# A change to a kernel

A Trainium2 kernel in raw Bass. Each change is traced through the code before it is run; then its result is given, and at the end why.

## The inputs

From the reference program:

~~~python
D_MODEL = 1024
BATCH = 1
SEQ = 256
DEPTH = 2
CHUNK = 64
N_A_LAYERS = max(1, DEPTH // 2)
N_B_LAYERS = DEPTH - N_A_LAYERS
N_HEADS = 16
HEAD_DIM = D_MODEL // N_HEADS
Q_BLOCK = 128
CONV_K = 31
N_EXPERTS = 16
N_GROUPS = 4
EXPERTS_PER_GROUP = N_EXPERTS // N_GROUPS
TOP_K = 2
D_EXPERT = D_MODEL
MOE_BLOCK = 256
ALPHA = (2.0 * DEPTH) ** 0.25
BETA = (8.0 * DEPTH) ** -0.25
LN_EPS = 1e-5
kernel_name = "yoco_conformer_fox_grouped_moe_deepnorm"
_drawn_inputs = setup_inputs
def setup_inputs(seed: int = 0) -> dict:
    key = jax.random.key(seed)
    ks = jax.random.split(key, 32)
    D, H, F, E = D_MODEL, N_HEADS, D_EXPERT, N_EXPERTS
    f32 = jnp.float32
    def nrm(i, shape, scale):
        return jax.random.normal(ks[i], shape, f32) * scale
    w_kvf = jnp.concatenate([
        nrm(20, (D, D), D ** -0.5),
        nrm(21, (D, D), BETA * D ** -0.5),
        nrm(22, (D, H), 0.1 * D ** -0.5)], axis=1)
    return {
        "x": nrm(0, (BATCH, SEQ, D), 1.0),
        "c": nrm(1, (BATCH, D), 1.0),
        "w_ada": nrm(2, (DEPTH, D, 6 * D), 0.1 * D ** -0.5),
        "b_ada": nrm(3, (DEPTH, 6 * D), 0.01),
        "ln_mix_g": 1.0 + nrm(4, (DEPTH, D), 0.02),
        "ln_mix_b": nrm(5, (DEPTH, D), 0.02),
        "ln_ffn_g": 1.0 + nrm(6, (DEPTH, D), 0.02),
        "ln_ffn_b": nrm(7, (DEPTH, D), 0.02),
        "w_pw1": nrm(8, (N_A_LAYERS, D, 2 * D), D ** -0.5),
        "b_pw1": nrm(9, (N_A_LAYERS, 2 * D), 0.01),
        "w_dw": nrm(10, (N_A_LAYERS, CONV_K, 1, D), CONV_K ** -0.5),
        "b_dw": nrm(11, (N_A_LAYERS, D), 0.01),
        "conv_ln_g": 1.0 + nrm(12, (N_A_LAYERS, D), 0.02),
        "conv_ln_b": nrm(13, (N_A_LAYERS, D), 0.02),
        "w_pw2": nrm(14, (N_A_LAYERS, D, D), BETA * D ** -0.5),
        "b_pw2": nrm(15, (N_A_LAYERS, D), 0.01),
        "w_ada_kv": nrm(16, (D, 2 * D), 0.1 * D ** -0.5),
        "b_ada_kv": nrm(17, (2 * D,), 0.01),
        "w_kvf": w_kvf,
        "b_f": 1.0 + 4.0 * jax.random.uniform(ks[23], (H,), f32),
        "w_q": nrm(24, (N_B_LAYERS, D, D), D ** -0.5),
        "w_o": nrm(25, (N_B_LAYERS, D, D), BETA * D ** -0.5),
        "router_w": nrm(26, (D, E), D ** -0.5),
        "router_b": nrm(27, (E,), 0.01),
        "w_gate": nrm(28, (DEPTH, E, D, F), D ** -0.5),
        "w_up": nrm(29, (DEPTH, E, D, F), D ** -0.5),
        "w_down": nrm(30, (DEPTH, E, F, D), BETA * F ** -0.5),
    }
def setup_inputs(seed=0):
    import zlib
    import numpy as np
    out = dict(_drawn_inputs(seed))
    spreads = {}
    factors = {'b_pw1': 3.617, 'conv_ln_g': 3.615, 'b_ada_kv': 4.046}
    for name, (base, spread) in spreads.items():
        noise = np.random.default_rng([zlib.crc32(name.encode()), seed]).standard_normal(out[name].shape)
        drawn = base * np.exp(spread * noise) if base else spread * noise
        out[name] = __import__('jax').numpy.asarray(drawn.astype(out[name].dtype))
    for name, factor in factors.items():
        out[name] = (out[name] * factor).astype(out[name].dtype)
    return out
~~~

## The kernel

This version passes the check below. Parts that the changes do not touch are left out, as marked.

~~~python
import collections
import math
from contextlib import ExitStack
import concourse.bass as bass
from concourse import mybir
F32 = mybir.dt.float32
I32 = mybir.dt.int32
ALU = mybir.AluOpType
ACT = mybir.ActivationFunctionType
AX = mybir.AxisListType
P = 128
BANK = 512
# ... lines 13 to 17 left out
def trunk_kernel(nc, x, c, w_ada, b_ada, ln_mix_g, ln_mix_b, ln_ffn_g, ln_ffn_b,
# ... lines 19 to 21 left out
    DEPTH, E, D, F = w_gate.shape
    SEQ = x.shape[1]
    TAPS = w_dw.shape[1]
    HEADS = b_f.shape[0]
    HD = D // HEADS
    GROUPS, PER = 4, 4
    TT = SEQ // P
    KD = D // P
    KH = KD // 2
# ... lines 31 to 33 left out
    assert (D, F, TT, HD, E, DEPTH) == (1024, 1024, 2, 64, GROUPS * PER, 2)
    QUART = D // STRIPS
    NC = QUART // P
# ... lines 37 to 42 stand in the diff
    SHIFTED = SEQ + 4 * (FOURS - 1)
    ADA_G = 4
    L_ADA0_G0 = 0
    L_PW1 = L_ADA0_G0 + ADA_G
    L_ADA0_G1 = L_PW1 + 4
    L_PW2 = L_ADA0_G1 + ADA_G
    L_ADA0_G2 = L_PW2 + 2
    L_ADAKV = L_ADA0_G2 + ADA_G
    L_MOE0 = L_ADAKV + ADA_G
    L_ADA1_G1 = L_MOE0 + 6 * E
    L_WK = L_ADA1_G1 + ADA_G
    L_WV = L_WK + 2
    L_ADA1_G0 = L_WV + 2
    L_WQ = L_ADA1_G0 + ADA_G
    L_WO = L_WQ + 2
    L_ADA1_G2 = L_WO + 2
    L_MOE1 = L_ADA1_G2 + ADA_G
# ... lines 60 to 62 left out
    BY_VECTOR = range(L_ADA1_G0, L_ADA1_G0 + ADA_G)
    home, earlier, due, opens = [], [], [], {}
# ... lines 65 to 76 left out
        earlier.append(None if i in opens else last_in.get(s))
# ... lines 78 to 104 left out
    with ctx:
        def sb(name, shape, dt=F32):
            return ctx.enter_context(nc.sbuf_tensor(name, shape, dt))
        def sem(name):
            return ctx.enter_context(nc.semaphore(name))
# ... lines 110 to 112 left out
        xs = sb("xs", [P, TT, D])
        hs = sb("hs", [P, TT, D])
        work = sb("work", [P, 7168 + KD * SEQ])
        hT = work[:, 7168:7168 + KD * SEQ].rearrange("p (k t) -> p k t", k=KD)
        rows = sb("rows", [P, BANK])
        colv = sb("colv", [P, KD, NROWS])
        cact = sb("cact", [P, KD])
# ... lines 120 to 123 left out
        ident = sb("ident", [P, P])
        before = sb("before", [P, P])
# ... lines 126 to 128 left out
        lncol = sb("lncol", [P, 8, KD])
        rescol = sb("rescol", [P, 4, KD])
        row_or_one = sb("row_or_one", [P, P])
        warm = sb("warm", [P, 1])
# ... lines 133 to 140 left out
        negm = sb("negm", [P, TT])
        stats = sb("stats", [P, TT, STRIPS, 6])
        mv = sb("mv", [P, TT, 2])
        rstd = sb("rstd", [P, TT])
# ... lines 145 to 206 left out
        rT = xs[:, :, :].rearrange("p t d -> p (t d)").rearrange("p (k t) -> p k t", k=KD)
# ... lines 208 to 214 left out
        PS = ctx.enter_context(nc.psum_tensor("PS", [P, 8, BANK], F32))
        B_GATE, B_UP, B_Y, B_M = 4, 5, 6, 7
# ... lines 217 to 234 left out
        rT_ready = sem("rT_ready")
# ... lines 236 to 255 left out
        n_half = sem("n_half")
        XT_begun = sem("XT_begun")
        x_kept = sem("x_kept")
        ada_done = sem("ada_done")
        ada_added = sem("ada_added")
        spread = sem("spread")
# ... lines 262 to 268 stand in the diff
        conv_summed = sem("conv_summed")
        conv_stacked = sem("conv_stacked")
        mean_done = sem("mean_done")
# ... lines 272 to 356 left out
        def by_chunk(a):
            return a.rearrange("s (h p k) -> s h k p", h=2, k=KH)
        def sums_chunks(t, h):
            tile = PS[:, 2 * h:2 * h + 2, QUART * t:QUART * (t + 1)]
            return tile.rearrange("s b (p k) -> s b p k", k=KH)
        def hs_chunks(t, h):
            tile = hs[:, t, h * HALF:(h + 1) * HALF]
            return tile.rearrange("s (k b p) -> s b p k", b=2, k=KH)
        def chunks(tile, t):
            return tile[:, t, :].rearrange("s (h k p) -> s h k p", h=2, k=KH)
        def stacks(i):
            tile = hflat[:, i * D:(i + 1) * D] if i < 2 else colrows
            return tile.rearrange("p (g m c) -> p g m c", g=4, c=32)
# ... lines 370 to 376 stand in the diff
        block = ctx.enter_context(nc.Block())
        @block.sync
        def _(sp):
            def load(index, source):
                if index in opens:
                    sp.wait_ge(logits_parted, 2 * opens[index] + 2)
                elif earlier[index] is not None:
# ... lines 384 to 407 left out
            sp.dma_start(cact[:, :], c.rearrange("o (p k) -> (o p) k", p=P)).then_inc(c_in, 16)
# ... lines 409 to 424 left out
        def _(pool):
            pool.memset(rows[:, :], 0.0).then_inc(rows_zeroed, 1)
            pool.wait_ge(rows_zeroed, 1)
            pool.memset(rows[ONE_ROW:ONE_ROW + 1, :], 1.0).then_inc(rows_zeroed, 1)
            pool.wait_ge(rows_zeroed, 2)
            pool.memset(ident[:, :], 0.0).then_inc(consts, 1)
# ... lines 431 to 458 left out
            pool.tensor_copy(row_or_one[:, :], ident[:, :]).then_inc(consts, 1)
# ... lines 460 to 462 left out
            for s in range(4):
                pool.tensor_copy(lane[32 * s:32 * s + 32, :], ident[32 * s:32 * s + 32, 32 * s:32 * s + 32]).then_inc(consts, 1)
# ... lines 465 to 467 left out
            pool.wait_ge(h_turned, 4)
# ... lines 469 to 483 left out
            def affine(to, gain, offset, scale, shift):
                pool.tensor_tensor(acol[:, to, 0, :], lncol[:, gain, :], mcol[:, scale[0], scale[1], :], ALU.mult).then_inc(acol_part, 1)
                pool.tensor_tensor(acol[:, to, 1, :], lncol[:, offset, :], mcol[:, scale[0], scale[1], :], ALU.mult).then_inc(acol_part, 1)
# ... lines 487 to 506 left out
            affine(OF_KV, FFN_G, FFN_B, (ROW_KV, 1), (ROW_KV, 0))
# ... lines 508 to 513 left out
        def _(act):
            def load_rows(row, src):
                act.dma_start(rows[row:row + src.shape[0], :], src).then_inc(rows_in, 16)
            for t in range(TT):
                act.dma_start(xs[:, t, :], x[0, t * P:(t + 1) * P, :]).then_inc(x_in, 16)
            act.wait_ge(c_in, 16)
            act.activation(cact[:, :], cact[:, :], ACT.Silu).then_inc(c_acted, 1)
            act.wait_ge(rows_zeroed, 2)
            for l in range(DEPTH):
# ... lines 523 to 529 stand in the diff
            for r in range(4):
                act.dma_start(brow[32 * r:32 * r + 1, :], b_pw2).then_inc(brow_in, 16)
            act.wait_ge(c_acted, 1)
            act.activation(warm[:, :], cact[:, 0:1], ACT.Sigmoid)
            turned = [0]
            def copy_hT(scale, shift, ready=None):
                if ready is not None:
                    act.wait_ge(acol_ready, ready)
                for b in (0, 2):
                    act.wait_ge(h_turned, 4 * turned[0] + b + 1)
# ... lines 540 to 546 stand in the diff
                cols[0] += 1
                act.wait_ge(col_done, cols[0])
                n = end - first
                act.activation(mcol[:, first:end, :, :].rearrange("p r v k -> p (r v k)").rearrange("p (r q j) -> p j q r", q=4, j=4),
                               PS[:, bank, 0:16 * n].rearrange("p (j q r) -> p j q r", j=4, q=4), ACT.Copy).then_inc(col_copied, 1)
            def keep_g2(l):
                act.wait_ge(g2_spread, l + 1)
                act.activation(g2b, PS[:, (7, 6)[l], BANK - QUART:BANK], ACT.Copy).then_inc(g2_kept, 1)
            norms = [0]
            def layer_norm_root(*columns_of):
                l, of_moe = divmod(norms[0] // TT, 2)
                if not of_moe:
                    act.wait_ge(y_ready, l + 1)
                    for t in range(TT):
                        act.activation(hs[:, t, :], PS[:, 2 * t:2 * t + 2, :].rearrange("p b n -> p (b n)"),
                                       ACT.Copy).then_inc(y_read, 1)
                for t in range(TT):
                    act.wait_ge(ln_var, norms[0] + 1)
                    act.activation(rstd[:, t:t + 1], mv[:, t, 1:2], ACT.Sqrt, bias=eps[:, 0:1]).then_inc(ln_sd, 1)
                    norms[0] += 1
                if norms[0] < 2 * TT * DEPTH:
# ... lines 568 to 591 stand in the diff
                def hidden_of(n, j):
                    act.wait_ge(gate_done, n)
                    act.activation(hh, gate_ps, ACT.Silu).then_inc(sil_ready, 1)
                    take_x(n + 1)
                    act.wait_ge(hh_turned, n)
                    act.activation(hhT_all[:, bass.ds(j * QUART, QUART)], hhT_ps, ACT.Copy).then_inc(hhT_kept, 1)
                def result_of(n, j):
                    act.wait_ge(hhT_kept, n + 1)
                    act.wait_ge(yb_copied, n)
                    act.activation(hhT.rearrange("p c s -> p (c s)"), hhT_all[:, bass.ds(j * QUART, QUART)],
                                   ACT.Copy).then_inc(hhT_copied, 1)
                act.wait_ge(routed, l + 1)
                take_x(act.snap(n_act) + 1)
                for e in range(E):
                    blocks = act.value_load(blocks_i[0:1, e:e + 1], min_val=1, max_val=MOST)
                    if e == 1 and l == 0:
                        copy_cols(B_UP, ROW_KV, ROW_KV + 1)
# ... lines 609 to 619 left out
            act.activation(colv[:, :, :], PS[:, 6, 0:KD * 40].rearrange("p (k r) -> p k r", r=40)[:, :, 0:NROWS],
                           ACT.Copy).then_inc(cols_copied, 1)
# ... lines 622 to 624 left out
            def copy_taps():
                act.wait_ge(taps_spread, 1)
                spread4 = PS[:, 7, 0:4 * 64].rearrange("p (g k m) -> p g k m", g=4, k=KD)
                act.activation(taps4[:, :, :, 0:FOURS - 1], spread4[:, :, :, 0:FOURS - 1], ACT.Copy).then_inc(taps_copied, 1)
                act.activation(taps4[0:96, :, :, FOURS - 1:FOURS], spread4[0:96, :, :, FOURS - 1:FOURS],
                               ACT.Copy).then_inc(taps_copied, 1)
            act.wait_ge(cols_copied, 1)
            for f in range(KD):
# ... lines 633 to 635 left out
                act.activation(SG[:, f % 2, :], PS[:, f % 4, SEQ:2 * SEQ], ACT.Sigmoid,
                               bias=colv[:, f, ROW_BB:ROW_BB + 1]).then_inc(sig_ready, 1)
                if f == 1:
# ... lines 639 to 647 stand in the diff
                if n >= SHIFTS:
                    act.wait_ge(shift_used, n - SHIFTS + 1)
                act.activation(shifted(n), PS[:, 5 + n % 3, 0:SHIFTED], ACT.Copy).then_inc(shift_copied, 1)
            def take_conv(i):
                f = CONV_PE[i]
                act.wait_ge(shift_used, 4 * (i + 1))
                act.activation(CV[:, f, :], PS[:, f % 4, 0:SEQ], ACT.Identity,
                               bias=colv[:, f, ROW_BDW:ROW_BDW + 1]).then_inc(conv_stacked, 1)
# ... lines 656 to 665 left out
            act.activation(crstd, PS[:, 6, 0:SEQ], ACT.Sqrt, scale=1.0 / D, bias=eps[:, 0:1]).then_inc(csd_ready, 1)
            for k in range(KD):
                act.wait_ge(cnorm_ready, k + 1)
                act.activation(hT[:, k, :], CV[:, k, :], ACT.Silu, bias=colv[:, k, ROW_LNB:ROW_LNB + 1],
                               scale=colv[:, k, ROW_LNG:ROW_LNG + 1]).then_inc(z_ready, 1)
# ... lines 671 to 675 left out
            for b in range(4):
                act.wait_ge(k_done, 1)
                act.activation(KT[:, 2 * b:2 * b + 2, :], PS[:, b, :].rearrange("p (k t) -> p k t", k=2),
                               ACT.Copy).then_inc(k_copied, 1)
            copy_cols(1, 4, 5)
            for kk in range(2):
                act.wait_ge(f_parted, kk + 1)
                act.activation(fparts[:, kk, :], PS[:, 2 + kk, 0:SEQ], ACT.Copy).then_inc(f_kept, 1)
            copy_hT(acol[:, OF_Q, 0, :], acol[:, OF_Q, 1, :], 3)
            act.wait_ge(fz_ready, 1)
            act.activation(fe, fe, ACT.Exp, scale=-1.0).then_inc(fe_ready, 1)
            act.wait_ge(fe_ready, 1)
            act.activation(fe, fe, ACT.Ln, bias=ones[:, 0:1]).then_inc(fln_ready, 1)
            def take_q(i):
                act.wait_ge(q_done, i + 1)
                act.activation(QT[:, i, :], PS[:, (i + 1) % 2, SEQ:2 * SEQ], ACT.Copy,
                               scale=float(HD) ** -0.5).then_inc(q_copied, 1)
            def probs(i):
# ... lines 694 to 696 left out
                for r in range(2):
                    for t in range(TT):
                        bank = 4 + 2 * (i % 2) + r
# ... lines 700 to 703 left out
            def take_pT(i):
# ... lines 705 to 707 left out
                act.activation(PRT[1], PS[:, 3, 0:3 * P], ACT.Copy).then_inc(pT_copied, 1)
            def take_o(i):
                act.wait_ge(o_done, i + 1)
                act.activation(QT[:, i, :], PS[:, i % 2, 0:SEQ], ACT.Copy).then_inc(o_copied, 1)
# ... lines 712 to 727 left out
            for t in range(TT):
                act.wait_ge(x_done, t + 1)
                act.dma_start(out[0, t * P:(t + 1) * P, :], xs[:, t, :]).then_inc(out_done, 16)
            act.wait_ge(out_done, 16 * TT)
        @block.tensor
        def _(pe):
# ... lines 734 to 743 left out
            def bias_rows(index, bank):
                pe.wait_ge(rows_in, ROWS)
                pe.wait_ge(ada_added, adas[0])
# ... lines 747 to 755 left out
            def ada_load(index, j, bank):
                if j == 2:
                    bias_rows(index, bank)
                arrived(index + j)
                for kk in range(2):
                    k = 2 * j + kk
                    for q in range(4):
                        last = pe.matmul(PS[32 * q:32 * q + 32, bank, :], cact[:, k:k + 1].to_broadcast([P, 32]),
                                         quarter(index + j, kk, 2)[:, q * BANK:(q + 1) * BANK],
                                         start=(k == 0), stop=(k == KD - 1), tile_position=(0, 32 * q),
                                         skip_group_check=True)
                        if kk == q == 0:
                            behind(last)
                if j < ADA_G - 1:
                    last.then_inc(half_free, 1)
                else:
                    last.then_inc(ada_done, 1)
                    owed[0] = 1
# ... lines 774 to 777 left out
            def spread_row(row, bank):
                n = spreads[0]
                if n >= 2:
                    pe.wait_ge(spread_used, n - 1)
                for i in range(2):
                    strip = slice(row(i) // 32 * 32, row(i) // 32 * 32 + 32)
                    last = pe.matmul(PS[:, bank + i, :], ident[strip, row(i):row(i) + 1].to_broadcast([32, P]), rows[strip, :],
                                     start=True, stop=True, tile_position=(strip.start, 0), skip_group_check=True)
                    if i == 0:
                        behind(last)
                last.then_inc(spread, 1)
                spreads[0] += 1
            def spread_g2(l):
                for q in range(STRIPS):
                    s, first, row = 2 + q // 2, QUART * (q % 2), 32 * (2 + q // 2) + 3 * l + 3
                    last = pe.matmul(PS[32 * q:32 * q + 32, (7, 6)[l], BANK - QUART:BANK],
                                     ident[32 * s:32 * s + 32, row:row + 1].to_broadcast([32, 32]),
                                     rows[32 * s:32 * s + 32, first:first + QUART], start=True, stop=True,
                                     tile_position=(32 * s, 32 * q), skip_group_check=True)
                last.then_inc(g2_spread, 1)
            def columns(bank, first, end):
                n = end - first
                for j in range(4):
                    last = pe.matmul(PS[:, bank, 4 * n * j:4 * n * (j + 1)].rearrange("p (q r) -> p q r", q=4), rows[:, j:BANK:4],
                                     ident[:, :].rearrange("p (q r) -> p q r", q=4)[:, :, first:end],
                                     start=True, stop=True, skip_group_check=True)
                    if j == 0:
                        behind(last)
                last.then_inc(col_done, 1)
# ... lines 807 to 829 stand in the diff
                        between()
                    arrived(index + h)
                    for kk in range(KH):
                        k = KH * h + kk
                        if chunk_ready is not None:
                            pe.wait_ge(chunk_ready, k + 1)
                        for t in range(TT):
                            for q in range(2):
                                last = pe.matmul(PS[:, banks + 2 * t + q, :], moving[:, k, t * P:(t + 1) * P],
                                                 quarter(index + h, kk, KH)[:, q * BANK:(q + 1) * BANK],
                                                 start=(k == 0 and not begun), stop=(k == KD - 1), skip_group_check=True)
# ... lines 841 to 844 left out
                last.then_inc(done, 1)
                owed[0] = 1
            def project_T(index, banks, done, between=()):
                for h in range(2):
                    arrived(index + h)
                    for kk in range(KH):
                        k = KH * h + kk
                        for f in range(KD):
                            last = pe.matmul(PS[:, banks + f // 2, (f % 2) * SEQ:(f % 2 + 1) * SEQ],
                                             quarter(index + h, kk, KH)[:, f * P:(f + 1) * P], hT[:, k, :],
                                             start=(k == 0 and f % 2 == 0), stop=(k == KD - 1),
                                             skip_group_check=True)
                            if k == f == 0:
                                behind(last)
                    if h == 0:
                        last.then_inc(half_free, 1)
                        for rows in between:
                            rows()
                last.then_inc(done, 1)
# ... lines 864 to 870 stand in the diff
                                         rw[:, 2 * q:2 * q + 2, :].rearrange("p k e -> p (k e)"), hT[:, 2 * q + kk, :],
                                         start=True, stop=True, tile_position=(0, 32 * q), skip_group_check=True)
# ... lines 873 to 881 left out
                def residual():
                    pe.wait_ge(rT_ready, l + 1)
                    for t in range(TT):
                        for k in range(KD):
                            for half in range(2):
                                of = slice(64 * half, 64 * half + 64)
                                bank, at = 2 * (k // KH) + half, QUART * t + k % KH
                                pe.matmul(PS[:, bank, at:at + QUART - 3:KH], rT[of, k, t * P:(t + 1) * P], ident[of, of],
# ... lines 890 to 899 stand in the diff
                pe.matmul(PS[:, B_UP, E:2 * E], before[:, :], r_sel[:, 1, :], start=False, stop=True)
# ... lines 901 to 908 stand in the diff
                        for q in range(STRIPS):
                            last = pe.matmul(X_ps[SLOTS * q:SLOTS * (q + 1), :], G[:, t, :],
                                             hs[:, t, q * QUART:(q + 1) * QUART], start=(t == 0),
                                             stop=(t == TT - 1), tile_position=(0, SLOTS * q),
                                             skip_group_check=True)
# ... lines 914 to 916 left out
                def turn_x(n):
                    pe.wait_ge(X_copied, n + l)
                    for cc in range(NC):
                        last = pe.transpose(XT_ps[:, cc * P:(cc + 1) * P], Xg[:, cc * P:(cc + 1) * P], ident[:, :])
                    last.then_inc(X_turned, 1)
                def strips(load, h, rows, dst, signal):
                    arrived(load + h)
                    for kk in range(KH):
                        q, cc = divmod(KH * h + kk, NC)
                        for s in range(STRIPS):
                            last = pe.matmul(dst[SLOTS * s:SLOTS * (s + 1), :], rows[:, cc, SLOTS * q:SLOTS * (q + 1)],
                                             quarter(load + h, kk, KH)[:, QUART * s:QUART * (s + 1)],
                                             start=(h == 0 and kk == 0), stop=(h == 1 and kk == KH - 1),
# ... lines 930 to 943 left out
                def combine(n, closes=False):
                    pe.wait_ge(yb_copied, n)
                    pe.wait_ge(GWT_copied, n)
                    for t in range(TT):
                        for s in range(STRIPS):
                            last = pe.matmul(sums(t, s),
# ... lines 950 to 952 left out
                                      skip_group_check=True)
# ... lines 954 to 973 left out
                    strips(load + 4, 1, hhT, y_ps, down_done)
                pe.wait_ge(routed, l + 1)
# ... lines 976 to 983 stand in the diff
                        columns(B_UP, ROW_KV, ROW_KV + 1)
                        pe.wait_ge(col_copied, 3)
# ... lines 986 to 991 stand in the diff
                combine(pe.snap(m_pe) + 1, closes=True)
            n_pe = ctx.enter_context(pe.register("blocks_pe"))
# ... lines 994 to 997 left out
            ada_load(L_ADA0_G0, 0, 4)
            pe.wait_ge(consts, CONSTS)
            pe.wait_ge(x_in, 16 * TT)
            turn_h(lambda t, k: by_chunk(xs[:, t, :])[:, k // KH, k % KH, :])
            for j in range(1, ADA_G):
                if j == ADA_G - 1:
                    pe.wait_ge(colrows_in, COLROWS)
                    for k in range(KD):
                        last = pe.transpose(PS[:, 6, k * 40:k * 40 + NROWS], colrows[0:NROWS, k * P:(k + 1) * P],
                                            ident[0:NROWS, 0:NROWS])
                    last.then_inc(cols_turned, 1)
# ... lines 1009 to 1015 stand in the diff
                    for q in range(4):
                        for s in range(4):
                            of_shift = colv[:, :, s:TAPS:4]
                            last = pe.matmul(PS[32 * s:32 * s + 32, 7, 64 * q:64 * (q + 1)].rearrange("p (k m) -> p k m", k=KD)[:, :, 0:of_shift.shape[2]],
                                             ident[:, 32 * q:32 * q + 32], of_shift, start=True, stop=True,
                                             tile_position=(0, 32 * s), skip_group_check=True)
# ... lines 1022 to 1029 stand in the diff
                if f >= 4:
                    pe.wait_ge(u_ready, f - 3)
                if f % 2 == 0:
                    arrived(L_PW1 + f // 2)
# ... lines 1034 to 1039 stand in the diff
                        if g == k == 0:
                            behind(last)
                last.then_inc(u_mm, 1)
# ... lines 1043 to 1045 left out
            def shift_u(i):
                f = CONV_PE[i]
                pe.wait_ge(u_ready, f + 1)
                for q in range(4):
# ... lines 1050 to 1052 left out
                    for s in range(4):
                        last = pe.matmul(PS[32 * s:32 * s + 32, 5 + n % 3, 0:SHIFTED], ident[:, 32 * q:32 * q + 32],
                                         U[:, f, s:s + SHIFTED], start=True, stop=True, tile_position=(0, 32 * s),
                                         skip_group_check=True)
# ... lines 1057 to 1087 left out
            for t in range(TT):
                for q in range(2):
                    r = 32 * (2 * t + q)
                    pe.matmul(PS[:, 2 * t + q, :], ones[r:r + 1, :], brow[r:r + 1, q * BANK:(q + 1) * BANK],
                              start=True, stop=False, skip_group_check=True)
# ... lines 1093 to 1097 left out
            for j in range(2, ADA_G):
                ada_load(L_ADA0_G1, j, 4)
            project(L_PW2, 0, y_ready, chunk_ready=z_ready, begun=True)
            pe.wait_ge(ada_added, 2)
            spread_mod(0, 2, 4)
            ada(L_ADA0_G2, 6)
            pe.wait_ge(ada_added, 3)
            spread_g2(0)
            columns(7, 2, 4)
            turn_n(1)
            moe(L_MOE0, 0)
            for j in range(ADA_G - 1):
# ... lines 1110 to 1116 stand in the diff
                spread_ln(3, 0, 4)
            def sum_acc():
                pe.wait_ge(k_copied, 4)
                pe.wait_ge(acc_ready, 2)
                bias_rows(L_ADA1_G0, 0)
                for q in range(4):
                    last = pe.matmul(PS[32 * q:32 * q + 32, 0, :], ones[:, 0:32], acc[:, q * BANK:(q + 1) * BANK],
                                     start=False, stop=True, tile_position=(0, 32 * q), skip_group_check=True)
# ... lines 1125 to 1128 left out
            pe.wait_ge(ada_added, 6)
            columns(1, 4, 5)
            for kk in range(2):
                for q in range(4):
                    last = pe.matmul(PS[32 * q:32 * q + 32, 2 + kk, 0:SEQ], wf[:, 2 * q:2 * q + 2, :].rearrange("p k e -> p (k e)"),
                                     hT[:, 2 * q + kk, :], start=True, stop=True, tile_position=(0, 32 * q),
                                     skip_group_check=True)
# ... lines 1136 to 1140 left out
            pe.wait_ge(v_copied, 4)
            for t in range(TT):
                for kk in range(2):
# ... lines 1144 to 1156 stand in the diff
                    if i == PAIRS - 1 and k == KH - 1:
                        last.then_inc(half_free, 1)
                last.then_inc(q_done, 1)
# ... lines 1160 to 1163 left out
            for r in (0, HD):
                pe.matmul(PS[r:r + HEADS, 3, 0:P], ltok[:, 0, :], upto[:, :], start=True, stop=True,
                          tile_position=(0, r), skip_group_check=True)
                pe.matmul(PS[r:r + HEADS, 3, P:2 * P], ltok[:, 0, :], ones[:, :], start=True, stop=False,
                          tile_position=(0, r), skip_group_check=True)
                last = pe.matmul(PS[r:r + HEADS, 3, P:2 * P], ltok[:, 1, :], upto[:, :], start=False, stop=True,
                                 tile_position=(0, r), skip_group_check=True)
# ... lines 1171 to 1174 left out
            def scores(i):
# ... lines 1176 to 1178 left out
                for t in range(TT):
# ... lines 1180 to 1184 left out
                    for r in range(2):
                        h = slice(HD * r, HD * r + HD)
                        one = HD * r + 2 * i + r
                        last = pe.matmul(PS[:, 4 + 2 * (i % 2) + r, o:o + n], ident[h, one:one + 1].to_broadcast([HD, P]),
                                         nfc[h, 0:n], start=False, stop=True, tile_position=(HD * r, 0),
                                         skip_group_check=True)
# ... lines 1191 to 1228 left out
            pe.wait_ge(ada_added, 7)
# ... lines 1230 to 1236 left out
        def _(dve):
# ... lines 1238 to 1242 left out
            turned, adas, spreads, norms, ys = [0], [0], [0], [0], [0]
            def copy_hT(scale, shift, ready=None):
                if ready is not None:
                    dve.wait_ge(acol_ready, ready)
                for b in (1, 3):
                    dve.wait_ge(h_turned, 4 * turned[0] + b + 1)
# ... lines 1249 to 1255 stand in the diff
                dve.wait_ge(ada_done, adas[0])
                if adas[0] > 1:
                    dve.wait_ge(ada_added, adas[0] - 1)
                dve.scalar_tensor_tensor(out=rows[:, :], in0=PS[:, bank, :], scalar=lane[:, row:row + 1],
                                         in1=rows[:, :], op0=ALU.mult, op1=ALU.add).then_inc(ada_added, 1)
# ... lines 1261 to 1264 left out
            def with_row(bank, dst, src, op, done=None):
                row = spread_banks(bank)
                for t in range(TT):
                    last = dve.tensor_tensor(dst(t), src(t), row if done is not None else by_chunk(row), op)
                    if done is not None:
                        last.then_inc(done, 1)
                if done is None:
                    last.then_inc(spread_used, 1)
                    dve.wait_ge(spread_used, spreads[0])
            def keep_x(banks):
                x_of = lambda t: by_chunk(xs[:, t, :])
                with_row(banks[0], x_of, lambda t: chunks(hs, t), ALU.mult)
                with_row(banks[1], x_of, x_of, ALU.add)
            def close_sublayer(ada_next=None, done=None):
# ... lines 1279 to 1286 left out
                else:
                    row = spread_banks(4)
                    for t in range(TT):
                        dve.wait_ge(y_read, TT * l + t + 1)
                        last = dve.tensor_tensor(hs[:, t, :], hs[:, t, :], row, ALU.mult)
                    last.then_inc(spread_used, 1)
                    dve.wait_ge(spread_used, spreads[0])
                    for t in range(TT):
                        last = dve.scalar_tensor_tensor(out=xs[:, t, :], in0=xs[:, t, :], scalar=ALPHA, in1=hs[:, t, :],
                                                        op0=ALU.mult, op1=ALU.add)
                    link(last)
                    for t in range(TT):
                        for q in range(2):
                            last = dve.bn_stats(stats[:, t, q, :], xs[:, t, q * BANK:(q + 1) * BANK])
                link(last)
                for t in range(TT):
                    dve.bn_aggr(mv[:, t, :], stats[:, t, 0:parts_of, :].rearrange("p q s -> p (q s)")).then_inc(ln_var, 1)
                norms[0] += 2
                if ada_next is not None:
                    add_ada(*ada_next)
                dve.wait_ge(ln_sd, norms[0])
                link(dve.reciprocal(rstd[:, :], rstd[:, :]))
                if done is None:
                    dve.scalar_tensor_tensor(out=negm[:, :], in0=mv[:, :, 0], scalar=-1.0, in1=rstd[:, :],
# ... lines 1311 to 1324 stand in the diff
                                             PS[:, 0:STRIPS, QUART * t:QUART * (t + 1)], mv[:, t, 0:1], rstd[:, t:t + 1],
                                             ALU.subtract, ALU.mult)
                link(last)
                row = spread_banks(6)
                for t in range(TT):
                    last = dve.tensor_tensor(xs[:, t, :], xs[:, t, :], row, ALU.mult)
                last.then_inc(spread_used, 1)
                dve.wait_ge(spread_used, spreads[0])
                with_row(4, lambda t: xs[:, t, :], lambda t: xs[:, t, :], ALU.add, done)
            def ranks(rank, values, rows):
                n = values.shape[-1]
                mine = values.unsqueeze(3).to_broadcast([P, rows, n, n])
                others = values.unsqueeze(2).to_broadcast([P, rows, n, n])
                dve.tensor_tensor(r_gt[:, 0:rows], others, mine, ALU.is_gt)
                link(dve.tensor_tensor(r_ge[:, 0:rows], others, mine, ALU.is_ge))
                link(dve.tensor_tensor(r_ge[:, 0:rows], r_ge[:, 0:rows],
                                       lower[:, :, :].unsqueeze(1).to_broadcast([P, rows, n, n]), ALU.mult))
                link(dve.tensor_tensor(r_ge[:, 0:rows], r_ge[:, 0:rows], r_gt[:, 0:rows], ALU.max))
                link(dve.tensor_reduce(rank, r_ge[:, 0:rows], AX.X, ALU.add))
            def moe(l):
# ... lines 1345 to 1351 left out
                dve.tensor_tensor(r_ex[:, :, :], r_p[:, :, :], r_s[:, :].unsqueeze(2).to_broadcast([P, TT, E]),
                                  ALU.subtract).then_inc(lmax_ready, 1)
# ... lines 1354 to 1397 left out
                dve.tensor_tensor(place[1][:, :], place[1][:, :], place[0][:, :], ALU.subtract).then_inc(counted, 1)
# ... lines 1399 to 1436 left out
                def result_of(n):
                    for i in range(2):
                        last = dve.tensor_scalar(late[i][:, :], late[i][:, :], float(SLOTS), None, ALU.subtract)
# ... lines 1440 to 1454 left out
                dve.tensor_tensor(r_wn[:, :, :], r_wn[:, :, :], r_hit[:, :, :], ALU.subtract).then_inc(weighed, 1)
                dve.wait_ge(weighed, WEIGHED * l + 4)
                dve.tensor_reduce(share[1][:, :], r_wn[:, :, :], AX.X, ALU.add).then_inc(weighed, 1)
                for i in range(2):
                    dve.tensor_copy(late[i][:, :], place[i][:, :]).then_inc(weighed, 1)
# ... lines 1460 to 1466 stand in the diff
                    with dve.Fori(0, blocks):
                        hidden_of(dve.snap(n_dve) + 1)
# ... lines 1469 to 1480 left out
            dve.wait_ge(rows_in, ROWS)
            add_ada(1, 4)
# ... lines 1483 to 1578 left out
            for t in range(TT):
                for q in range(2):
                    dve.wait_ge(v_done, 1)
                    dve.tensor_copy(V[:, t, q * BANK:(q + 1) * BANK], PS[:, 4 + 2 * t + q, :]).then_inc(v_copied, 1)
# ... lines 1583 to 1590 left out
            dve.scalar_tensor_tensor(out=ltok, in0=fz, scalar=0.0, in1=fe, op0=ALU.min,
                                     op1=ALU.subtract).then_inc(logf_ready, 1)
# ... lines 1593 to 1648 left out
~~~

## The check

Each version is built for the chip and then run in the instruction-level simulator with its race detector on. The run must end, and the outputs must be finite and agree with the reference within bounds. A version can fail by a data race, a semaphore race, a deadlock, NaN or inf, wrong values, a read of memory that it has not written, or a refusal by the build. The simulator fills memory that was never written with NaN and refuses most reads of bytes that still belong to an earlier tile.

## Change 1, to the kernel above

~~~diff
--- before.py
+++ after.py
@@ -37,6 +37,7 @@
     assert HALF == BANK and SLOTS * STRIPS == P
     ROW_KV, MOD_ROWS = 7, 8
     BIAS_ROW, BIAS_KV, NORM_ROW, ONE_ROW = 8, 40, 72, 96
+    NORM_ROWS = (NORM_ROW, NORM_ROW + 32)
     ROW_BA, ROW_BB, ROW_BDW, ROW_LNG, ROW_LNB = range(TAPS, TAPS + 5)
     NROWS = TAPS + 5
     FOURS = (TAPS + 3) // 4
@@ -262,7 +263,9 @@
         spread_used = sem("spread_used")
         h_ready = sem("h_ready")
         h_turned = sem("h_turned")
-        hT_copied = sem("hT_copied")
+        hT_by_act = sem("hT_by_act")
+        hT_by_dve = sem("hT_by_dve")
+        rT_begun = sem("rT_begun")
         u_mm = sem("u_mm")
         sig_ready = sem("sig_ready")
         u_ready = sem("u_ready")
@@ -370,7 +373,7 @@
         CONSTS = 25
         COLROWS = 16 * 6
         ROUTER = 16 * 6
-        ROWS = 16 * 7
+        ROWS = 16 * 11
         MIX_G, MIX_B, FFN_G, FFN_B = 0, 2, 4, 6
         OF_FFN0, OF_KV, OF_Q, OF_FFN1 = range(4)
         COUNTED, WEIGHED = 4, 7
@@ -523,7 +526,8 @@
                 load_rows(BIAS_ROW + 12 * l, b_ada[l].rearrange("(r n) -> r n", n=BANK))
             load_rows(BIAS_KV, b_ada_kv.rearrange("(r n) -> r n", n=BANK))
             for n, w in enumerate((ln_mix_g, ln_mix_b, ln_ffn_g, ln_ffn_b)):
-                load_rows(NORM_ROW + 4 * n, w.rearrange("l (h n) -> (l h) n", n=BANK))
+                for h in range(2):
+                    load_rows(NORM_ROWS[h] + 2 * n, w[:, h * BANK:(h + 1) * BANK])
             for r, w in ((0, w_dw[0, 0:16, 0, :]), (16, w_dw[0, 16:TAPS, 0, :]), (ROW_BA, b_pw1.rearrange("o (r d) -> (o r) d", r=2)), (ROW_BDW, b_dw),
                          (ROW_LNG, conv_ln_g), (ROW_LNB, conv_ln_b)):
                 act.dma_start(colrows[r:r + w.shape[0], :], w).then_inc(colrows_in, 16)
@@ -540,7 +544,7 @@
                     for k in (2 * b, 2 * b + 1):
                         last = act.activation(hT[:, k, :], PS[:, b, (k % 2) * SEQ:(k % 2 + 1) * SEQ], ACT.Identity,
                                               bias=shift[:, k:k + 1], scale=scale[:, k:k + 1])
-                    last.then_inc(hT_copied, 1)
+                    last.then_inc(hT_by_act, 1)
                 turned[0] += 1
             cols = [0]
             def copy_cols(bank, first, end):
@@ -568,24 +572,28 @@
                     act.wait_ge(shift_ready, norms[0] // TT)
                     if of_moe:
                         for t in range(TT):
-                            last = act.activation(hs_chunks(t, 1), sums_chunks(t, 1), ACT.Identity, bias=negm[:, t:t + 1],
-                                                  scale=rstd[:, t:t + 1])
-                        last.then_inc(n_half, 1)
+                            act.activation(hs_chunks(t, 1), sums_chunks(t, 1), ACT.Identity, bias=negm[:, t:t + 1],
+                                           scale=rstd[:, t:t + 1]).then_inc(n_half, 1)
                         return
-                    act.activation(chunks(hs, 1)[:, 1], by_chunk(xs[:, 1, :])[:, 1], ACT.Identity, bias=negm[:, 1:2],
-                                   scale=rstd[:, 1:2]).then_inc(n_half, 1)
+                    for t in range(TT):
+                        act.activation(chunks(hs, t)[:, 1], by_chunk(xs[:, t, :])[:, 1], ACT.Identity, bias=negm[:, t:t + 1],
+                                       scale=rstd[:, t:t + 1]).then_inc(n_half, 1)
                     copy_cols(*columns_of)
                     if l == 0:
                         keep_g2(0)
             def moe(l):
+                def residual_T(chunks_of, done):
+                    for k in chunks_of:
+                        last = act.activation(rT[:, k, :], PS[:, k // 2, (k % 2) * SEQ:(k % 2 + 1) * SEQ], ACT.Identity,
+                                              bias=rescol[:, 2 + l, k:k + 1], scale=rescol[:, l, k:k + 1])
+                    last.then_inc(done, 1)
+                residual_T(range(2), rT_begun)
                 act.wait_ge(logits_parted, 2 * l + 1)
                 act.activation(parts[:, 0, :], PS[:, B_GATE, 0:SEQ], ACT.Copy).then_inc(parts_kept, 1)
                 act.wait_ge(lmax_ready, l + 1)
                 act.activation(r_ex[:, :, :], r_ex[:, :, :], ACT.Exp).then_inc(lexp_ready, 1)
-                for k in range(KD):
-                    last = act.activation(rT[:, k, :], PS[:, k // 2, (k % 2) * SEQ:(k % 2 + 1) * SEQ], ACT.Identity,
-                                          bias=rescol[:, 2 + l, k:k + 1], scale=rescol[:, l, k:k + 1])
-                last.then_inc(rT_ready, 1)
+                residual_T(range(2, KD), rT_ready)
+                act.activation(warm[:, :], cact[:, 0:1], ACT.Silu)
                 def take_x(n):
                     act.wait_ge(X_summed, n + l)
                     act.activation(Xg, X_ps, ACT.Copy).then_inc(X_copied, 1)
@@ -639,9 +647,9 @@
                     copy_taps()
                 if f == 4:
                     act.wait_ge(lncol_done, 1)
-                    norm_cols = PS[:, 5, 0:64].rearrange("p (j v h) -> p j v h", j=4, h=2)
-                    act.activation(lncol[:, :, :].rearrange("p v (h j) -> p j v h", h=2), norm_cols, ACT.Copy)
-                    act.activation(rescol[:, :, :].rearrange("p v (h j) -> p j v h", h=2), norm_cols[:, :, 0:4, :], ACT.Copy,
+                    norm_cols = PS[:, 5, 0:64].rearrange("p (j h v) -> p j h v", j=4, h=2)
+                    act.activation(lncol[:, :, :].rearrange("p v (h j) -> p j h v", h=2), norm_cols, ACT.Copy)
+                    act.activation(rescol[:, :, :].rearrange("p v (h j) -> p j h v", h=2), norm_cols[:, :, :, 0:4], ACT.Copy,
                                    scale=ALPHA).then_inc(lncol_in, 1)
             def take_shifted(n):
                 act.wait_ge(u_shifted, n + 1)
@@ -807,23 +815,28 @@
             def spread_mod(l, v, bank):
                 spread_row(lambda i: 32 * (2 * (v % 2) + i) + 1 + 3 * l + v // 2, bank)
             def spread_ln(n, l, bank):
-                spread_row(lambda i: NORM_ROW + 4 * n + 2 * l + i, bank)
+                spread_row(lambda i: NORM_ROWS[i] + 2 * n + l, bank)
             hs_turned = [0]
-            def turn_h(chunk):
-                n = hs_turned[0]
-                for b in range(4):
-                    for k in (2 * b, 2 * b + 1):
-                        for t in range(TT):
-                            last = pe.transpose(PS[:, b, (k % 2) * SEQ + t * P:(k % 2) * SEQ + (t + 1) * P],
-                                                chunk(t, k), ident[:, :])
-                    last.then_inc(h_turned, 1)
+            def turn_h(chunk, norms=None):
+                for t in range(TT):
+                    if norms is not None:
+                        of_sums = norms % 2 == 0
+                        pe.wait_ge(h_ready, TT * (norms - 1) + (TT if of_sums else t + 1))
+                        pe.wait_ge(n_half, TT * (norms - 1) + (TT if of_sums else t + 1))
+                    for k in range(KD):
+                        last = pe.transpose(PS[:, k // 2, (k % 2) * SEQ + t * P:(k % 2) * SEQ + (t + 1) * P],
+                                            chunk(t, k), ident[:, :])
+                        if t == TT - 1 and k % 2 == 1:
+                            last.then_inc(h_turned, 1)
                 hs_turned[0] += 1
             def turn_n(norms):
-                pe.wait_ge(h_ready, norms)
-                pe.wait_ge(n_half, norms)
-                turn_h(lambda t, k: hs[:, t, k * P:(k + 1) * P])
-            def h_there():
-                pe.wait_ge(hT_copied, 4 * hs_turned[0])
+                turn_h(lambda t, k: hs[:, t, k * P:(k + 1) * P], norms)
+            def h_there(k):
+                by = (hT_by_act, hT_by_dve)[k // 2 % 2]
+                pe.wait_ge(by, 2 * hs_turned[0] - 1 + k // KH)
+            def all_h_there():
+                h_there(KD - 3)
+                h_there(KD - 1)
             def project(index, banks, done, chunk_ready=None, moving=hT, between=None, begun=False):
                 for h in range(2):
                     if h == 1 and between is not None:
@@ -864,7 +877,7 @@
                 owed[0] = 1
             def moe(index, l):
                 pe.wait_ge(router_in, ROUTER)
-                h_there()
+                all_h_there()
                 for kk in range(2):
                     for q in range(4):
                         last = pe.matmul(PS[32 * q:32 * q + 32, (B_GATE, B_M)[kk], 0:SEQ],
@@ -890,10 +903,9 @@
                                           start=(t == 0 and k % KH == 0), stop=True, tile_position=(64 * half, 0),
                                           skip_group_check=True)
                 if l == 0:
-                    for j in range(ADA_G - 1):
-                        ada_load(L_ADAKV, j, B_GATE)
-                else:
-                    residual()
+                    pe.wait_ge(rT_begun, 1)
+                    for j in range(2):
+                        ada_load(L_ADAKV, j, 0)
                 pe.wait_ge(sel_ready, l + 1)
                 pe.matmul(PS[:, B_UP, 0:E], before[:, :], r_sel[:, 0, :], start=True, stop=True)
                 pe.matmul(PS[:, B_UP, E:2 * E], ones[:, :], r_sel[:, 0, :], start=True, stop=False)
@@ -901,8 +913,8 @@
                 pe.matmul(PS[:, B_M, 0:E], ones[:, :], r_sel[:, 0, :], start=True, stop=False)
                 pe.matmul(PS[:, B_M, 0:E], ones[:, :], r_sel[:, 1, :], start=False, stop=True).then_inc(pos_done, 1)
                 if l == 0:
-                    ada_load(L_ADAKV, ADA_G - 1, B_GATE)
-                    residual()
+                    for j in range(2, ADA_G):
+                        ada_load(L_ADAKV, j, 0)
                 def sum_x(n):
                     pe.wait_ge(G_built, n + l)
                     for t in range(TT):
@@ -976,8 +988,6 @@
                 pe.wait_ge(g2_kept, l + 1)
                 sum_x(pe.snap(n_pe) + 1)
                 turn_x(pe.snap(n_pe) + 1)
-                if l == 0:
-                    pe.wait_ge(ada_added, 4)
                 for e in range(E):
                     blocks = pe.value_load(blocks_i[0:1, e:e + 1], min_val=1, max_val=MOST)
                     if e == 1 and l == 0:
@@ -986,6 +996,10 @@
                     with pe.Fori(0, blocks):
                         hidden_of(pe.snap(n_pe) + 1, index + 6 * e)
                         pe.reg_add(n_pe, n_pe, 1)
+                    if e == 0:
+                        if l == 0:
+                            pe.wait_ge(ada_added, 4)
+                        residual()
                     with pe.Fori(0, blocks):
                         result_of(pe.snap(m_pe) + 1, index + 6 * e)
                         pe.reg_add(m_pe, m_pe, 1)
@@ -1009,7 +1023,6 @@
                 ada_load(L_ADA0_G0, j, 4)
             pe.wait_ge(ada_added, 1)
             columns(5, 1, 2)
-            h_there()
             for f in range(KD):
                 if f == 2:
                     pe.wait_ge(cols_copied, 1)
@@ -1022,8 +1035,9 @@
                     last.then_inc(taps_spread, 1)
                 if f == 3:
                     for j in range(4):
-                        last = pe.matmul(PS[:, 5, 16 * j:16 * (j + 1)], rows[:, j:BANK:4], ident[:, NORM_ROW:NORM_ROW + 16],
-                                         start=True, stop=True, skip_group_check=True)
+                        of_norms = ident[:, :].rearrange("p (q r) -> p q r", q=4)[:, 2:4, NORM_ROW % 32:NORM_ROW % 32 + 8]
+                        last = pe.matmul(PS[:, 5, 16 * j:16 * (j + 1)].rearrange("p (h v) -> p h v", h=2), rows[:, j:BANK:4],
+                                         of_norms, start=True, stop=True, skip_group_check=True)
                         if j == 0:
                             behind(last)
                     last.then_inc(lncol_done, 1)
@@ -1034,6 +1048,8 @@
                 tile = slot(L_PW1 + f // 2).rearrange("p (k v f) -> p k v f", k=KD, v=2)
                 for g in range(2):
                     for k in range(KD):
+                        if f == g == 0 and k % 2 == 0:
+                            h_there(k)
                         last = pe.matmul(PS[:, f % 4, g * SEQ:(g + 1) * SEQ],
                                          tile[:, k, g, (f % 2) * P:(f % 2 + 1) * P],
                                          hT[:, k, :], start=(k == 0), stop=(k == KD - 1), skip_group_check=True)
@@ -1110,7 +1126,7 @@
                 ada_load(L_ADA1_G1, j, 6)
             turn_n(2)
             ada_load(L_ADA1_G1, ADA_G - 1, 6)
-            h_there()
+            all_h_there()
             def ffn_rows():
                 pe.wait_ge(ada_added, 5)
                 spread_ln(2, 0, 6)
@@ -1144,13 +1160,16 @@
                     last = pe.matmul(PS[:, 7, t * HEADS:(t + 1) * HEADS], fparts[:, kk, t * P:(t + 1) * P],
                                      lane[:, kk * HEADS:(kk + 1) * HEADS], start=(kk == 0), stop=(kk == 1))
             last.then_inc(f_done, 1)
-            h_there()
             def query(i):
                 if i >= 5:
                     pe.wait_ge(o_copied, i - 4)
                 for k in range(KD):
                     if i == 0 and k % KH == 0:
                         arrived(L_WQ + k // KH)
+                    if i == 0 and k % 2 == 0:
+                        h_there(k)
+                        if k == 0:
+                            h_there(2)
                     last = pe.matmul(PS[:, (i + 1) % 2, SEQ:2 * SEQ],
                                      quarter(L_WQ + k // KH, k % KH, KH)[:, i * P:(i + 1) * P], hT[:, k, :],
                                      start=(k == 0), stop=(k == KD - 1), skip_group_check=True)
@@ -1249,7 +1268,7 @@
                     for k in (2 * b, 2 * b + 1):
                         last = dve.tensor_scalar(hT[:, k, :], PS[:, b, (k % 2) * SEQ:(k % 2 + 1) * SEQ],
                                                  scale[:, k:k + 1], shift[:, k:k + 1], ALU.mult, ALU.add)
-                    last.then_inc(hT_copied, 1)
+                    last.then_inc(hT_by_dve, 1)
                 turned[0] += 1
             def add_ada(row, bank):
                 adas[0] += 1
@@ -1311,14 +1330,12 @@
                                              op0=ALU.mult, op1=ALU.mult).then_inc(shift_ready, 1)
                     if of_moe:
                         for t in range(TT):
-                            last = dve.tensor_scalar(hs_chunks(t, 0), sums_chunks(t, 0), mv[:, t, 0:1], rstd[:, t:t + 1],
-                                                     ALU.subtract, ALU.mult)
-                        last.then_inc(h_ready, 1)
+                            dve.tensor_scalar(hs_chunks(t, 0), sums_chunks(t, 0), mv[:, t, 0:1], rstd[:, t:t + 1],
+                                              ALU.subtract, ALU.mult).then_inc(h_ready, 1)
                         return
-                    dve.tensor_scalar(chunks(hs, 1)[:, 0], by_chunk(xs[:, 1, :])[:, 0], mv[:, 1, 0:1], rstd[:, 1:2],
-                                      ALU.subtract, ALU.mult)
-                    dve.tensor_scalar(chunks(hs, 0), by_chunk(xs[:, 0, :]), mv[:, 0, 0:1], rstd[:, 0:1],
-                                      ALU.subtract, ALU.mult).then_inc(h_ready, 1)
+                    for t in range(TT):
+                        dve.tensor_scalar(chunks(hs, t)[:, 0], by_chunk(xs[:, t, :])[:, 0], mv[:, t, 0:1], rstd[:, t:t + 1],
+                                          ALU.subtract, ALU.mult).then_inc(h_ready, 1)
                     return
                 for t in range(TT):
                     last = dve.tensor_scalar(xs[:, t, :].rearrange("p (b n) -> p b n", b=STRIPS),
@@ -1460,7 +1477,7 @@
                 dve.wait_ge(weighed, WEIGHED * (l + 1))
                 take_xT(dve.snap(n_dve) + 1)
                 if l == 0:
-                    add_ada(ROW_KV, B_GATE)
+                    add_ada(ROW_KV, 0)
                 build_GW(dve.snap(m_dve) + 1)
                 for e in range(E):
                     blocks = dve.value_load(blocks_i[0:1, e:e + 1], min_val=1, max_val=MOST)
~~~

### Trace

1. Hunks in order.
- `NORM_ROWS = (72, 104)`: new row bases in `rows`.
- Semaphores: `hT_copied` becomes `hT_by_act` and `hT_by_dve`; `rT_begun` is new.
- `ROWS` 112 → 176; the norm loads are split by half.
- `copy_hT` on Act and Vector: new semaphore names.
- `layer_norm_root`: one `n_half` per t; Act now takes half 1 of both t.
- Act `moe`: `residual_T` in two parts, plus a Silu on `warm`.
- `norm_cols`: order (j h v).
- `spread_ln`, `turn_h` (t outermost, per-t waits), `turn_n`, `h_there(k)`, `all_h_there`.
- PE `moe`: ADAKV moves from bank 4 to bank 0; `residual()` and `wait_ge(ada_added, 4)` move after expert 0's hidden loop.
- PW1 and `query`: per-chunk waits; `lncol` matmul with a strided `ident`.
- Vector: `h_ready` per t; `add_ada(ROW_KV, 0)`.

2. Rows. Halves occupy 72..79 and 104..111 (base + 2n + l, n 0..3, l 0..1). Modulation uses in-strip rows 1..7, biases 8..31 and 40..43, and `ONE_ROW` is 96. No overlap. The loads number 2 + 1 + 8 = 11, and 16·11 = 176, matching `ROWS`. `w[:, h*BANK:(h+1)*BANK]` is [2, 512] into two rows of 512.

3. `spread_ln`: for i = 0 the strip is 64..95, for i = 1 it is 96..127, with tile rows 64 and 96. Could two row tiles hit one bank? The targets are `bank + i`, two different banks. The one-hot `ident` column picks 72+2n+l or 104+2n+l, as loaded; other rows in the strip are zeroed, `ONE_ROW` or modulation sums, all finite.

4. `lncol`. The `ident` view [P, 4, 32] sliced `[2:4, 8:16]` names columns 72..79 and 104..111, so the output is [P, 2, 8] in 16 columns. The reader splits 64 as j=4, h=2, v=8; the destination `"p v (h j) -> p j h v"` has the same shape. v = 2n+l, so `MIX_G..FFN_B` = 0, 2, 4, 6 still hold. `rescol` takes v 0..3: gains for l at 0, 1 and offsets at 2, 3, matching `rescol[:, l]` and `rescol[:, 2 + l]`.

5. Counts for `h_there`. Act does b = 0, 2 and Vector b = 1, 3, one increment each, so two per turn per semaphore. For turn 1, k=0 waits Act ≥ 1, k=2 Vector ≥ 1, k=4 Act ≥ 2, k=6 Vector ≥ 2. `all_h_there` is h_there(5), h_there(7): both at 2n. Each semaphore has one producer engine, so each count identifies particular copies.

6. PW1 with partial waits. Can PE write a bank still being copied out? f=0 writes only bank 0, after h_there(0), which means Act finished bank 0. All four chunk waits fall within f = g = 0, so f=1 (bank 1) comes after every copy. `query(0)` writes bank 1 while Vector may be reading it; the extra `h_there(2)` at k=0 closes that. `query(1)` uses bank 0, already freed. Lines 1160 to 1163 are left out.

7. `turn_h`. Each bank gets its t=0 transposes first, then at t=1 an increment on odd k: 0..3 in bank order. Act's wait for b+1 therefore sees both t, as PE matmuls complete in program order. No engine reads bank b before its increment.

8. `turn_n` counts. Norm 1: t=0 waits 1, t=1 waits 2. Norm 2 is `of_sums`: both trips wait 2+2 = 4, needed because Vector and Act still read banks 0..3 as sums. Norm 3: 5, then 6. Producers give two per norm on both semaphores. For odd norms, could t=0's writes to banks 0..3 overtake readers of y? Act's copies give `y_read`; Vector waits for both t before forming `xs`, hence before `h_ready`. Ordered.

9. Act now also reads `xs[:, 0]` half 1 and writes `hs` half 1. Its wait is `shift_ready`, which follows Vector's reads of `hs` and the statistics. Vector writes half 0 only: disjoint. Does a later `xs` write overtake that read? In the mix sublayers the next writer is Act's own `rT`, behind `h_turned`, which needs both halves of both t. `keep_x` reads `hs` only after `spread` from PE; the spreads printed after `turn_n(2)` follow its wait for n_half ≥ 4. Its call site is left out.

10. Early `residual_T(range(2), rT_begun)`. It reads bank 0; the preceding `copy_hT` waited for b=0's `h_turned`. It writes `rT[:, 0:2]`, the same bytes as part of `xs`; all `xs` readers for this norm precede `h_turned`. The remaining k=2..7 include bank 3, for which Act itself waited only through b=2. Closed by `logits_parted`: PE raises it after `all_h_there`, hence after the fourth transpose group. Vector meanwhile reads banks 1 and 3, not bank 0.

11. ADAKV in bank 0. `pe.wait_ge(rT_begun, 1)` follows Act's last read of bank 0, so the loads do not meet a reader; `residual_T(range(2, KD))` touches banks 1..3. Vector reads via `add_ada(ROW_KV, 0)` after the fourth `ada_done`. PE then starts `residual()`, which restarts banks 0..3, only after `ada_added` ≥ 4 (G0, G1, G2, KV) and `rT_ready` ≥ l+1. Formerly the ada wait protected bank 4 from the gate matmul; Vector no longer reads bank 4 for it.

12. Does expert 0's hidden loop need banks 0..3 or finished residuals? The former order held residuals there through that loop, covering whole banks (256·t plus 256 columns), so the loop cannot write them without spoiling the passing version. `combine` adds there, and the printed call follows result work; lines 954 to 973 are left out. `columns(B_UP, ROW_KV, ...)` occurs at e == 1, after the moved wait.

13. Deadlock question. Act raises `rT_begun` straight after `copy_hT`, which waits for earlier PE turns and for `acol_ready`. `rT_ready` needs `logits_parted` and `lmax_ready`, both before PE's new wait on it. Vector's `add_ada` needs ADAKV loads that PE issues before `sum_x`. The weight loads keep their order: ADAKV, then MOE0. No cycle appears.

14. Residual bank use: half 0 and half 1 sit on row tiles 0 and 64 but in different banks (`2 * (k // KH) + half`), and start is set once per bank. ADAKV's stale sums are overwritten since the first matmul clears the bank's bits, as the Trainium skill's PSUM page states. For l=1 the move leaves the same banks idle meanwhile.

15. `warm` is written again by Act from `cact`, finished long before behind `c_acted`; no shown line reads `warm`. Legal operands.

16. Weighing: the riskiest new access is ADAKV's sum in bank 0 followed by `residual()`. It is closed by `pe.wait_ge(rT_begun, 1)` in front and `pe.wait_ge(ada_added, 4)` behind. Counts, rows and banks agree throughout; remaining doubt lies in left-out lines. The forecast is a pass.

Verdict before the run: it passes the check (chance of passing: 87 in 100).

### Result

The version passed the check. It also gave the right result on a Trainium2 chip.

## Why change 1 passed

A near version failed with a data race:

~~~text
PsumBankConflict: PSUM bank conflict (core 0): PE WRITE(PS) and the earlier DVE READ(PS) both use PSUM bank 0, partitions 0-31, and nothing orders them: the earlier instruction is DVE instruction #694 and engine PE is only synchronized with DVE instructions through #693.
[cut]
~~~

From that version to this one:

~~~diff
--- before.py
+++ after.py
@@ -821,6 +821,7 @@
                 for t in range(TT):
                     if norms is not None:
-                        pe.wait_ge(h_ready, TT * (norms - 1) + t + 1)
-                        pe.wait_ge(n_half, TT * (norms - 1) + t + 1)
+                        of_sums = norms % 2 == 0
+                        pe.wait_ge(h_ready, TT * (norms - 1) + (TT if of_sums else t + 1))
+                        pe.wait_ge(n_half, TT * (norms - 1) + (TT if of_sums else t + 1))
                     for k in range(KD):
                         last = pe.transpose(PS[:, k // 2, (k % 2) * SEQ + t * P:(k % 2) * SEQ + (t + 1) * P],
@@ -1168,4 +1169,6 @@
                     if i == 0 and k % 2 == 0:
                         h_there(k)
+                        if k == 0:
+                            h_there(2)
                     last = pe.matmul(PS[:, (i + 1) % 2, SEQ:2 * SEQ],
                                      quarter(L_WQ + k // KH, k % KH, KH)[:, i * P:(i + 1) * P], hT[:, k, :],
~~~

The riskiest place is the second norm, where Vector and Act still read the MoE sums out of PSUM. `sums_chunks(t, 0)` is `PS[:, 0:2, ...]`, columns 0..255 for t = 0 and 256..511 for t = 1, so both of Vector's reads touch banks 0 and 1. Act's `sums_chunks(t, 1)` does the same in banks 2 and 3. The transposes for t = 0 write those banks.

Change 1 makes `h_ready` rise once per t. The near version waited `TT * (norms - 1) + t + 1`, which is 3 for norm 2 at t = 0, so PE could write bank 0 while Vector read t = 1. The message fits: PE is ordered after DVE instruction #693, likely the t = 0 read, and conflicts with #694, likely the t = 1 read. It does not name the source lines. The second hunk, `h_there(2)` in `query`, guards bank 1, which `query(0)` writes; the message names bank 0, so it concerns the first hunk.

Here `(TT if of_sums else t + 1)` makes both waits 4 on both trips. Odd norms read `xs` from SBUF, so their waits of 1 then 2, and 5 then 6, expose no sums. The kernel before the change raised `h_ready` only after both t.

The deciding rule is in the Trainium skill's PSUM page: two engines may not touch one bank and quadrant at once, whatever the columns. The message applies the same rule. The near version on a chip: not run.

The trace in hindsight. The forecast was right. Step 8 decided it: it computed "2+2 = 4" for norm 2 and gave the reason, that Vector and Act "still read banks 0..3 as sums"; the near version's conflict in bank 0 confirms that reason for Vector's reads; for Act's reads of banks 2 and 3 it rests on the code. 

Recounted: 11 row loads give 176; norm 3 waits 5 then 6; `all_h_there` waits for two increments per turn on each semaphore.

Steps 6, 9 and 12 rested in part on left-out lines: lines 1160 to 1163, the call site of `keep_x`, and lines 954 to 973. The pass settles those doubts for the checked inputs in the simulator, and the outputs were also right on the chip.

To carry over. When a completion signal is split from once per norm to once per tile, check whether the other tile's source still lies in a PSUM bank that the released engine will write. Disjoint columns of one bank do not make an early start safe.
